# A change to a kernel

A Trainium2 kernel in raw Bass. Each change is traced through the code before it is run; then its result is given, and at the end why.

## The inputs

From the reference program:

~~~python
D_MODEL = 1024
BATCH = 1
SEQ = 512
DEPTH = 1
DEC_BATCH = 8
DEC_SEQ = 1
PAST_LEN = 1024
PAGE_SIZE = 128
N_GROUPS = 3
GROUP_WINDOWS = (128, 512, 2048)
GROUP_DILATIONS = (1, 4, 16)
HEADS_PER_GROUP = 8
HEAD_DIM = 64
ATTN_WIDTH = HEADS_PER_GROUP * HEAD_DIM
QKV_WIDTH = N_GROUPS * ATTN_WIDTH
CONV_CH = D_MODEL
CONV_WIDTH = 31
D_FF = 4 * D_MODEL
BLOCK = 128
IN_WIDTH = 3 * QKV_WIDTH + 2 * CONV_CH + 2 * D_MODEL
EPS = 1e-6
ATTN_SCALE = 1.0 / math.sqrt(HEAD_DIM)
kernel_name = "dilated_swa_conformer_conv_gated_hybrid_step"
_drawn_inputs = setup_inputs
def setup_inputs(seed: int = 0) -> dict:
    key = jax.random.key(seed)
    ks = jax.random.split(key, 24)
    f32 = jnp.float32
    nrm = lambda k, shape, scale: jax.random.normal(k, shape, f32) * scale
    inp = {}
    inp['x_prompt'] = nrm(ks[0], (BATCH, SEQ, D_MODEL), 1.0)
    inp['x_sample'] = nrm(ks[1], (DEC_BATCH, DEC_SEQ, D_MODEL), 1.0)
    for g in range(N_GROUPS):
        lb = min(GROUP_WINDOWS[g], PAST_LEN)
        shape = (DEPTH, DEC_BATCH, lb, HEADS_PER_GROUP, HEAD_DIM)
        inp['cache_k%d' % (g + 1)] = nrm(ks[2 + 2 * g], shape, 1.0)
        inp['cache_v%d' % (g + 1)] = nrm(ks[3 + 2 * g], shape, 1.0)
    inp['state_conv'] = nrm(ks[8], (DEPTH, DEC_BATCH, CONV_WIDTH - 1, CONV_CH), 0.5)
    inp['norm1_g'] = 1.0 + nrm(ks[9], (DEPTH, D_MODEL), 0.05)
    inp['w_in'] = nrm(ks[10], (DEPTH, D_MODEL, IN_WIDTH), D_MODEL ** -0.5)
    inp['q_norm_g'] = 1.0 + nrm(ks[11], (DEPTH, N_GROUPS, HEAD_DIM), 0.05)
    inp['k_norm_g'] = 1.0 + nrm(ks[12], (DEPTH, N_GROUPS, HEAD_DIM), 0.05)
    inp['conv_w'] = nrm(ks[13], (DEPTH, CONV_WIDTH, CONV_CH), CONV_WIDTH ** -0.5)
    inp['conv_b'] = nrm(ks[14], (DEPTH, CONV_CH), 0.01)
    inp['conv_ln_g'] = 1.0 + nrm(ks[15], (DEPTH, CONV_CH), 0.05)
    inp['conv_ln_b'] = nrm(ks[16], (DEPTH, CONV_CH), 0.01)
    inp['w_attn_out'] = nrm(ks[17], (DEPTH, ATTN_WIDTH, D_MODEL), ATTN_WIDTH ** -0.5)
    inp['w_conv_out'] = nrm(ks[18], (DEPTH, CONV_CH, D_MODEL), CONV_CH ** -0.5)
    inp['w_o'] = nrm(ks[19], (DEPTH, D_MODEL, D_MODEL), D_MODEL ** -0.5)
    inp['norm2_g'] = 1.0 + nrm(ks[20], (DEPTH, D_MODEL), 0.05)
    inp['w_ff1'] = nrm(ks[21], (DEPTH, D_MODEL, D_FF), D_MODEL ** -0.5)
    inp['w_ff2'] = nrm(ks[22], (DEPTH, D_FF, D_MODEL), D_FF ** -0.5)
    return inp
def setup_inputs(seed=0):
    import zlib
    import numpy as np
    out = dict(_drawn_inputs(seed))
    spreads = {}
    factors = {'q_norm_g': 8.0, 'conv_b': 8.0, 'conv_ln_g': 2.84, 'conv_ln_b': 8.0}
    for name, (base, spread) in spreads.items():
        noise = np.random.default_rng([zlib.crc32(name.encode()), seed]).standard_normal(out[name].shape)
        drawn = base * np.exp(spread * noise) if base else spread * noise
        out[name] = __import__('jax').numpy.asarray(drawn.astype(out[name].dtype))
    for name, factor in factors.items():
        out[name] = (out[name] * factor).astype(out[name].dtype)
    return out
~~~

## The kernel

This version passes the check below. Parts that the changes do not touch are left out, as marked.

~~~python
from contextlib import ExitStack
import concourse.bass as bass
from concourse import mybir
F32 = mybir.dt.float32
F32R = mybir.dt.float32r
I32 = mybir.dt.int32
ALU = mybir.AluOpType
ACT = mybir.ActivationFunctionType
AX = mybir.AxisListType
P = 128
D = 1024
KT = D // P
TP = 512
NB = TP // P
TS = 8
T = TP + TS
HT = T // 2
G = 3
HEADS = 8
E = 64
AW = HEADS * E
CW = 31
EPS = 1e-6
BIG = 1e30
HIGHEST = 3e38
RES = 4
RJ = TP // RES
DIL = (1, 4, 16)
CACHE = (128, 512, 1024)
SROWS = (128, 128, 67)
SKEYS = sum(SROWS)
COL_Q, COL_K, COL_V = 0, G * AW, 2 * G * AW
COL_GA = 3 * G * AW
COL_GB = COL_GA + D
COL_GATE_A = COL_GB + D
COL_GATE_C = COL_GATE_A + D
U_GLU = 0
U_QKV = U_GLU + 16
PER_T = 9 + 2
U_CGATE = U_QKV + 4 * PER_T
U_COUT = U_CGATE + 8
U_AOUT = U_COUT + 8
U_WO = U_AOUT + 4
U_FF = U_WO + 8
GLU_TAPS = 8
SQ_TREE = ((0, 1, 2, 0), (2, 3, 4, 0), (0, 2, 0, 2), (4, 5, 6, 0), (6, 7, 8, 0), (4, 6, 0, 5), (0, 4, 0, 6))
GATE_PARTS = ((2, 2), (2, 1), (2, 1), (1, 1))
TB_PER_T = 28
TAP_SLOTS = (1, 0, 0, 3, 3, 3, 4, 4, 7, 3, 4, 4, 4, 6)
def conv_schedule():
    taps = [(tile, tap) for tap in range(GLU_TAPS, CW) for tile in range(2)]
    cuts, at = [], 0
    for n in TAP_SLOTS:
        cuts.append(taps[at:at + n])
        at += n
    assert at >= len(taps)
    return cuts
def build_step(nc, x_prompt, x_sample, cache_k1, cache_v1, cache_k2, cache_v2, cache_k3, cache_v3,
# ... lines 59 to 65 left out
    def rows(a):
        return a[0].rearrange("b r h e -> b r (h e)")
    ctx = ExitStack()
    with ctx:
        def sem(name):
            return ctx.enter_context(nc.semaphore(name))
        BASE = 16512
        def place(name, shape, dt, at):
            size = 4
            for n in shape[1:]:
                size *= n
            at = (at + 31) // 32 * 32
            return nc.alloc_sbuf_tensor_at(name, shape, dt, offset=BASE + at), at + size
# ... lines 79 to 88 left out
        ident, pos = place("ident", [P, P], F32, pos)
# ... lines 90 to 98 left out
        NCV = CW + 4
# ... lines 100 to 103 left out
        s_small, pos = place("s_small", [P, 16], F32, pos)
# ... lines 105 to 109 left out
        UW = CW - 1 + T
# ... lines 111 to 114 left out
        QR = pos
# ... lines 116 to 123 left out
        state_sum, at = place("state_sum", [P, E], F32, at)
# ... lines 125 to 129 left out
        TQ = TP + G * TS
# ... lines 131 to 143 left out
        GEND = QR + 4 * 17656
# ... lines 145 to 153 left out
        SAMPLE_END = at
# ... lines 155 to 157 left out
        KB = at
# ... lines 159 to 166 left out
        GA = at
        gate_a, at = place("gate_a", [P, KT, T], F32, at)
        s_prob, at = place("s_prob", [TS * HEADS, SKEYS], F32, at)
# ... lines 170 to 172 left out
        SMALL = at
# ... lines 174 to 210 left out
        ps = ctx.enter_context(nc.psum_tensor("ps", [P, 8, 512], F32))
        SC_COL = 300
        def x_psum(i):
            if i < NB:
                return ps[:, 2 * i:2 * i + 2, :].rearrange("p h (k c) -> p (h k) c", k=4)
            return ps[:, 4, 0:KT * TS].rearrange("p (k c) -> p k c", k=KT)
        def pair(n):
            return ps[:, 2 * n:2 * n + 2, 0:HT]
        def halves(a):
            return a.rearrange("p (h c) -> p h c", h=2)
        gate_rows = nc.dram_tensor("gate_rows", [P, KT, T], F32).ap()
        scratch = nc.dram_tensor("new_qkv", [3, G * TS, AW], F32).ap()
        stat_store = nc.dram_tensor("stat_store", [4 * HEADS, 4, P], F32).ap()
        row_in = mask[0:32, :].rearrange("p (a c) -> p a c", a=4)
        def by_residue(a):
            return a.rearrange("p (r j) -> p j r", r=RES)
# ... lines 227 to 233 left out
        chan_in = sem("chan_in")
# ... lines 235 to 251 left out
        glu_sig_done = sem("glu_sig_done")
        u_done = sem("u_done")
        tap_done = sem("tap_done")
        sconv = sem("sconv")
# ... lines 256 to 315 left out
        s_exp = sem("s_exp")
        s_rs = sem("s_rs")
        s_pn = sem("s_pn")
# ... lines 319 to 362 left out
            def load(a, b, it, src, dst=None):
                sp.wait_ge(split_done, at_(a + 1, b, it))
                sp.dma_start(w_raw[a % 2][:, :, :] if dst is None else dst, src).then_inc(raw_full[a % 2], 16)
            def copy_rows(g, which, b, part=0, parts=1):
                src = rows((cache_k, cache_v)[which][g])
                dst = rows((sk, sv)[which][g])
                n = CACHE[g] - 1 if g < 2 else CACHE[g]
                skip = CACHE[g] - n
                r0, r1 = part * n // parts, (part + 1) * n // parts
                sp.dma_start(dst[bass.ds(b, 1), r0:r1, :], src[bass.ds(b, 1), skip + r0:skip + r1, :]).then_inc(copies, 16)
# ... lines 373 to 433 left out
        def qkv_pair(pe, unit, tt, t2):
            def cnt(per_t, n):
                return at_(per_t * t2 + n, 2 * per_t, tt)
            tb = [0]
            def bank():
                n = tb[0]
                tb[0] += 1
                pe.wait_ge(tb_free, cnt(TB_PER_T, n + 1))
                return 6 + n % 2
            def project(i):
                if i == 0:
                    if t2 or tt:
                        pe.wait_ge(exp_done, cnt(16, 0))
                elif i == 1:
                    pe.wait_ge(o_norm, cnt(2, 2))
                elif i == 2:
                    pe.wait_ge(gate_copied, cnt(2, 2))
                else:
                    pe.wait_ge(norm_done, cnt(6, i - 2))
                unit(U_QKV + PER_T * t2 + i, 2 * PER_T, tt, pair(i % 3), x_high, x_low).then_inc(unit_done, 1)
            gate_at = [0]
            def gate_parts(count):
                for _ in range(count):
                    f, k = gate_at[0] // KT, gate_at[0] % KT
                    gate_at[0] += 1
                    if k == 0:
                        pe.wait_ge(gate_copied, cnt(2, f + 2))
                    mm = unit(U_QKV + PER_T * t2 + 9 + f, 2 * PER_T, tt, pair(2), x_high, x_low, part=k)
                    if k == KT - 1:
                        mm.then_inc(unit_done, 1)
            def sums(i):
                pe.wait_ge(sq_split, cnt(6, i + 1))
                for h in range(2):
                    nb = bank()
                    for part in (sq_high, sq_low):
                        mm = pe.matmul(ps[:, nb, 0:HT], head_ones_r[:, :], part[:, i % 2, h * HT:(h + 1) * HT],
                                       start=part is sq_high, stop=part is sq_low)
                mm.then_inc(tb_full, 2)
            def kv_transposes(src):
                nb = bank()
                for blk in range(NB):
                    mm = pe.transpose(ps[:, nb, blk * P:(blk + 1) * P], src[:, blk * P:(blk + 1) * P], ident[:, :])
                mm.then_inc(tb_full, 1)
            def new_transposes():
                nb = bank()
                for n, rows_of in enumerate((qk[:, 0, TP:TQ], qk[:, G, TP:TQ], v_feat[:, 0, TP:TQ])):
                    mm = pe.transpose(ps[0:G * TS, nb, n * P:(n + 1) * P], rows_of, ident[:, :])
                mm.then_inc(tb_full, 1)
# ... lines 482 to 495 left out
            def turn(s):
                for hh in range(2):
                    pe.wait_ge(exp_done, cnt(16, 4 * s + 2 * hh + 2))
                    nb = bank()
                    for n in range(0 if s else 1, 4):
                        mm = pe.transpose(ps[:, nb, n * P:(n + 1) * P], probs[:, hh, n * P:(n + 1) * P], ident[:, :])
                    mm.then_inc(tb_full, 1)
            def attend(s):
                pe.wait_ge(tb_free, cnt(TB_PER_T, tb[0] + 2))
                here = slice(s * P, (s + 1) * P)
                for n, kb, g, nb, first, last in ((0, s - 1, 0, 2, True, False), (1, s, 0, 2, s == 0, True),
                                                  (2, s, 1, 3, True, False), (3, s, 2, 3, False, True)):
                    if kb < 0:
                        continue
                    for hh in range(2):
                        hp = slice(hh * E, (hh + 1) * E)
                        mm = pe.matmul(ps[hp, nb, here], v_tok[:, kb, g, hp], probs_t[:, hh, n * P:(n + 1) * P], start=first, stop=last)
                return mm
            for i in range(8):
                if i == 2:
                    pe.wait_ge(u_done, 8 + 2)
                project(i)
                if 1 <= i <= 6:
# ... lines 519 to 537 left out
            for s in range(NB):
# ... lines 539 to 543 left out
                if s + 1 == NB:
                    mm.then_inc(o_done, 1)
                    nb = bank()
                    pe.transpose(ps[0:32, nb, 0:P], stat[:, :], ident[:, :]).then_inc(tb_full, 1)
                gate_parts(GATE_PARTS[s][1])
            assert tb[0] == TB_PER_T and gate_at[0] == 2 * KT
        @block.tensor
        def _(pe):
            def unit(a, b, it, out, high, low, ready=None, k0=0, first=True, last=True, cols=None, part=None, hs=(0, 1)):
                if not part:
                    pe.wait_ge(split_done, at_(a + 1 + 2, b, it))
                wh, wl = w_high[a % 2], w_low[a % 2]
                nk = KT
                if cols is not None:
                    nk = 4
                    wh = wh[:, :, :].rearrange("p k n -> p (k n)").rearrange("p (k n) -> p k n", k=4)
                    wl = wl[:, :, :].rearrange("p k n -> p (k n)").rearrange("p (k n) -> p k n", k=4)
                for k in (range(nk) if part is None else (part,)):
                    if ready is not None:
                        ready(k)
                    n0 = 0 if cols is None else cols
                    for n, (w, x) in enumerate(((wh, high), (wh, low), (wl, high))):
                        for h in hs:
                            mm = pe.matmul(out[:, h, :], w[:, k, n0:n0 + P], x[:, k0 + k, h * HT:(h + 1) * HT],
                                           start=(first and k == 0 and n == 0), stop=(last and k == nk - 1 and n == 2))
                return mm
            pe.wait_ge(consts, 1)
            def x_transposes(i):
                n = P if i < NB else TS
                pe.wait_ge(x_scaled, i + 1)
                if i == NB:
                    pe.wait_ge(x_low_done, 3)
                for k in range(KT):
                    out = ps[:, 2 * i + k // 4, (k % 4) * P:(k % 4) * P + n] if i < NB else ps[:, 4, k * TS:(k + 1) * TS]
                    mm = pe.transpose(out, xn_tok[0:n, i % 2, k * P:(k + 1) * P], ident[0:n, 0:n])
                mm.then_inc(x_tr, 1)
            def warm(count):
                for n in range(count):
                    pe.transpose(ps[:, 7, 0:P], ident[:, :], ident[:, :])
# ... lines 583 to 586 left out
            warm(8)
            x_transposes(2)
            warm(18)
            pe.wait_ge(x_low_done, 3)
            unit(U_GLU, 0, 0, pair(0), x_high, x_low, hs=(0,))
            x_transposes(3)
            x_transposes(4)
            unit(U_GLU + 1, 0, 0, pair(1), x_high, x_low, hs=(0,))
            pe.wait_ge(x_low_done, 5)
            unit(U_GLU, 0, 0, pair(0), x_high, x_low, hs=(1,)).then_inc(unit_done, 1)
            pe.wait_ge(chan_in, 16 * 5)
            for k in range(KT):
                mm = pe.transpose(ps[:, 5, k * NCV:(k + 1) * NCV], chan_rows[:, k * P:(k + 1) * P], ident[0:NCV, 0:NCV])
            mm.then_inc(chan_tr, 1)
            unit(U_GLU + 1, 0, 0, pair(1), x_high, x_low, hs=(1,)).then_inc(unit_done, 1)
            pe.wait_ge(chan_done, 1)
            unit(U_GLU + 2, 0, 0, pair(2), x_high, x_low).then_inc(unit_done, 1)
            unit(U_GLU + 3, 0, 0, pair(3), x_high, x_low).then_inc(unit_done, 1)
            with pe.Fori(1, 3) as it:
                for j in range(4):
                    pe.wait_ge(u_done, at_(j // 2 + 1, 2, it))
                    unit(U_GLU + j, 4, it, pair(j), x_high, x_low).then_inc(unit_done, 1)
            for j in range(4):
                pe.wait_ge(u_done, j // 2 + 1 + 2 * 3)
                if j == 2:
                    pe.wait_ge(sconv, 2)
                    by_parity = ident[:, :].rearrange("p (n o) -> p n o", o=2)
                    for o in range(2):
                        mm = pe.matmul(ps[o * E:(o + 1) * E, 7, SC_COL:SC_COL + KT * TS], state_sum[:, :], by_parity[:, :, o], start=True, stop=True)
                    mm.then_inc(sconv, 1)
                unit(U_GLU + 12 + j, 0, 0, pair(j), x_high, x_low).then_inc(unit_done, 1)
            pe.wait_ge(u_done, 7 + 2)
            pe.wait_ge(head_ones_done, 1)
            for tt in range(2):
                for t2 in range(2):
                    qkv_pair(pe, unit, tt, t2)
            def tile(n, b, it):
                pe.wait_ge(tile_free, at_(n + 1, b, it))
                return pair(n % 2)
            pe.wait_ge(exp_done, 4 * 16)
            for j in range(8):
                if j == 1:
                    pe.wait_ge(o_norm, 2 + 8)
                unit(U_CGATE + j, 0, 0, tile(j, 0, 0), x_high, x_low).then_inc(unit_done, 1)
                if j == 0:
                    pe.wait_ge(gate_copied, 2 + 8)
                    pe.wait_ge(c_summed, 1 + KT)
                    for h in range(2):
                        for odd in range(2):
                            mm = pe.matmul(ps[:, 4 + h, 0:HT], ones[:, :], c_sum[:, odd, h * HT:(h + 1) * HT], start=odd == 0, stop=odd == 1)
                    mm.then_inc(mean_done, 1)
                if j == 1:
                    pe.wait_ge(tb_free, 2 + 4 * TB_PER_T)
                    for k in range(KT):
                        mm = pe.transpose(ps[0:CW - 1 + TS, 6 + k // 4, (k % 4) * P:(k % 4 + 1) * P],
                                          u_in[:, k, TP:UW], ident[:, :])
# ... lines 643 to 658 left out
                if j == 6:
                    pe.wait_ge(s_pn, 1)
                    at = 0
                    for g in range(G):
# ... lines 663 to 666 left out
            for j in range(8):
                unit(U_COUT + j, 0, 0, tile(8 + j, 0, 0), c_high, c_low,
                     ready=(lambda k: pe.wait_ge(c_low_done, k + 1)) if j == 0 else None).then_inc(unit_done, 1)
                if j == 1:
                    pe.wait_ge(s_ptc, 2)
# ... lines 672 to 698 left out
            for j in range(4):
                for c in range(2):
# ... lines 701 to 705 left out
                    mm = unit(U_AOUT + j, 0, 0, pair(n % 3), o_high, o_low, cols=c * P,
                              ready=(lambda k: pe.wait_ge(o_low_done, 1)) if n == 0 else None)
                    mm.then_inc(unit_done if c else half_done, 1)
                if j == 0:
# ... lines 710 to 721 left out
            with pe.Fori(0, 2) as it:
                for j in range(4):
                    unit(U_WO + j, 4, it, tile(24 + j, 4, it), c_high, c_low,
                         ready=(lambda k: pe.wait_ge(m_low, k + 1)) if j == 0 else None).then_inc(unit_done, 1)
            for c in range(2):
                base = U_FF + 32 * c
                tiles = 32 + 24 * c
                if c == 0:
                    for j in range(4):
                        unit(base + j, 0, 0, tile(tiles + j, 0, 0), x_high, x_low,
                             ready=(lambda k: pe.wait_ge(hn_low, k + 1)) if j == 0 else None).then_inc(unit_done, 1)
                        if j == 0:
                            pe.wait_ge(hss_sum, KT + 2)
# ... lines 735 to 741 left out
                def ff2(it):
                    for j in range(4):
                        n = j // 2
                        if j % 2 == 0:
                            out = tile(tiles + 16 + n, 2, it)
                        mm = unit(base + 16 + j, 4, it, out, hid_high, hid_low, k0=8 * (j % 2), first=(j % 2 == 0), last=(j % 2 == 1),
                                  ready=(lambda k: pe.wait_ge(hid_lo, 16 * c + 8 * (j % 2) + k + 1)) if n == 0 else None)
                        mm.then_inc(unit_done, 1)
                def y_transposes(n, b, it):
                    pe.wait_ge(tile_free, at_(tiles + 16 + n + 1 + 2, b, it))
                    pe.wait_ge(y_copied, at_(n + 1, b, it))
                    for blk in range(NB):
                        pe.transpose(ps[:, 4 + n % 2, blk * P:(blk + 1) * P], y_feat[:, n % 2, blk * P:(blk + 1) * P], ident[:, :])
                    pe.transpose(ps[0:TS, 6 + n % 2, 0:P], y_feat[:, n % 2, TP:T], ident[:, :]).then_inc(y_tr, 1)
                if c == 0:
                    with pe.Fori(0, 4) as it:
                        ff2(it)
                else:
                    def ff2_last(b, it, with_prev):
                        for j in range(4):
                            n = j // 2
                            if j % 2 == 0:
                                out = tile(tiles + 16 + n, b, it)
                            mm = unit(base + 16 + j, 2 * b, it, out, hid_high, hid_low, k0=8 * (j % 2), first=(j % 2 == 0), last=(j % 2 == 1),
                                      ready=(lambda k: pe.wait_ge(hid_lo, 16 * c + 8 * (j % 2) + k + 1)) if n == 0 else None)
                            mm.then_inc(unit_done, 1)
                            if j == 2:
                                y_transposes(0, b, it)
                            if j == 0 and with_prev:
                                y_transposes(-1, b, it)
# ... lines 772 to 775 left out
        def ln_silu(act, k):
            act.wait_ge(ln_scaled, k + 1)
            act.activation(conv[:, k, :], conv[:, k, :], ACT.Silu, scale=chan[:, k, C_LNG:C_LNG + 1],
                           bias=chan[:, k, C_LNB:C_LNB + 1]).then_inc(silu_done, 1)
            act.wait_ge(silu_done, k + 1)
            act.activation(c_high[:, k, :], conv[:, k, :], ACT.Copy).then_inc(c_high_done, 1)
        def act_pair(act, cast, done, tt, t2):
            def cnt(per_t, n):
                return at_(per_t * t2 + n, 2 * per_t, tt)
            def next_cast(i):
                cast(U_QKV + PER_T * t2 + i + 2, 2 * PER_T, tt)
            tb = [0]
            def copy_bank(dst, np_, ncols, view=None):
                n = tb[0]
                tb[0] += 1
                act.wait_ge(tb_full, cnt(TB_PER_T, n + 1))
                src = ps[0:np_, 6 + n % 2, 0:ncols]
                if view:
                    src = src.rearrange("p (b c) -> p b c", c=P)
                return act.activation(dst, src, ACT.Copy)
            def root(i):
                tb[0] += 2
                act.wait_ge(tb_full, cnt(TB_PER_T, tb[0]))
                act.activation(halves(rstd[:, i % 2, :]), ps[:, 6:8, 0:HT], ACT.Ln, scale=1.0 / E, bias=eps_col[:, :]).then_inc(tb_free, 2)
                act.wait_ge(tb_free, cnt(TB_PER_T, tb[0] + 2))
                act.activation(rstd[:, i % 2, :], rstd[:, i % 2, :], ACT.Exp, scale=-0.5).then_inc(rs_done, 1)
            for i in range(9):
                if i == 8:
                    act.wait_ge(rows_free, cnt(1, 1))
                    copy_bank(k_tok[:, :, 0, :], P, 512, True).then_inc(tb_free, 1)
                    copy_bank(k_tok[:, :, 1, :], P, 512, True).then_inc(tb_free, 1)
                if i < 8:
                    next_cast(i)
# ... lines 809 to 827 left out
            def exponent(s, parts=range(4)):
                for n in parts:
                    hh, y = n // 2, n % 2
                    c0, c1 = (2 * P, 4 * P) if y else (0 if s else P, 2 * P)
                    col = y * 8 + hh * 4 + s
                    if y == 0:
                        act.wait_ge(max_done, cnt(16, 4 * s + 2 * hh + 2))
                    act.activation(probs[:, hh, c0:c1], ps[:, hh, c0:c1], ACT.Exp, scale=-1.0, bias=stat[:, col:col + 1],
                                   accum_out=stat[:, 16 + col:17 + col]).then_inc(exp_done, 1)
            def gate_copy(f):
                next_cast(9 + f)
                act.activation(halves(gate_stage[:, f, :]), pair(2), ACT.Copy).then_inc(gate_copied, 1)
# ... lines 840 to 864 left out
            def cast(a, b, it):
                act.wait_ge(raw_full[a % 2], at_(16 * (a // 2 + 1), 8 * b, it))
                act.wait_ge(unit_done, at_(a + 1, b, it))
                act.activation(w_high[a % 2][:, :, :], w_raw[a % 2][:, :, :], ACT.Copy).then_inc(cast_done, 1)
            def done(a, b, it):
                act.wait_ge(unit_done, at_(a + 1 + 2, b, it))
# ... lines 871 to 873 left out
            def x_square(i):
                n = P if i < NB else TS
                act.wait_ge(x_in[i], 16)
                if i:
                    act.wait_ge(x_sq, i)
                act.activation(junk[0:n, :], x_tok[0:n, i, :], ACT.Square, accum_out=x_ss[0:n, i:i + 1]).then_inc(x_sq, 1)
                act.wait_ge(x_var, i + 1)
                act.activation(x_rstd[:, i:i + 1], x_rstd[:, i:i + 1], ACT.Sqrt).then_inc(x_sd, 1)
            def x_round(i):
                n = P if i < NB else TS
                act.wait_ge(x_tr, i + 1)
                act.activation(x_high[:, :, i * P:i * P + n], x_psum(i), ACT.Copy).then_inc(x_high_done, 1)
# ... lines 886 to 912 left out
            def ln_square(k):
                act.wait_ge(centred, k + 1)
                act.activation(ln_sq[:, k, :], conv[:, k, :], ACT.Square).then_inc(csq_done, 1)
# ... lines 916 to 1007 left out
                    def y_copy(n):
                        act.wait_ge(y_tr, n + 1)
                        if n >= 2:
                            act.wait_ge(y_out[n % 2], 32 * (n // 2))
                        act.activation(y_tok[:, n % 2, :, :].rearrange("p b c -> p (b c)"), ps[:, 4 + n % 2, :], ACT.Copy).then_inc(y_half, 1)
                        act.activation(ys_tok[:, n % 2, :], ps[0:TS, 6 + n % 2, 0:P], ACT.Copy).then_inc(y_copied, 1)
# ... lines 1014 to 1019 left out
        def x_part(dve, i):
            n = P if i < NB else TS
            dve.wait_ge(x_high_done, i + 1)
            dve.tensor_tensor(x_low[:, :, i * P:i * P + n], x_psum(i),
                              x_high[:, :, i * P:i * P + n].bitcast(F32), ALU.subtract).then_inc(x_low_done, 1)
        def tap(dve, n, k, before):
            dst = conv[:, bass.ds(n, 1), 0:TP].rearrange("p o c -> p (o c)")
            src = u_in[:, bass.ds(n, 1), k:k + TP].rearrange("p o c -> p (o c)")
            w = chan[:, bass.ds(n, 1), k:k + 1].rearrange("p o c -> p (o c)")
            if k == 0:
                dve.tensor_scalar(dst, src, w, chan[:, bass.ds(n, 1), C_BIAS:C_BIAS + 1].rearrange("p o c -> p (o c)"),
                                  ALU.mult, ALU.add).then_inc(tap_done, 1)
            else:
                dve.wait_ge(tap_done, before)
                dve.scalar_tensor_tensor(dst, src, w, dst, ALU.mult, ALU.add).then_inc(tap_done, 1)
        def c_part(dve, k):
            dve.wait_ge(c_high_done, k + 1)
            dve.tensor_tensor(c_low[:, k, :], conv[:, k, :], c_high[:, k, :].bitcast(F32), ALU.subtract).then_inc(c_low_done, 1)
        def dve_pair(dve, split, tt, t2, glu_taps):
            def cnt(per_t, n):
                return at_(per_t * t2 + n, 2 * per_t, tt)
            t = 2 * tt + t2
            def dots(t, step):
# ... lines 1043 to 1048 left out
                if step != 1:
                    dve.wait_ge(k2_in if step else k01_in, 32 * (t + 1))
                    dve.wait_ge(q2_in if step else q01_in, 32 * (t + 1))
                    dve.tensor_tensor(keys, keys, queries, ALU.mult).then_inc(kq_done, 1)
                if step:
                    dve.wait_ge(kq_done, 2 * t + step)
# ... lines 1055 to 1059 left out
            def taps(slot):
                for tile, k in cuts[slot]:
                    n = tt * 4 + 2 * t2 + tile
                    before = at_(8 * GLU_TAPS + per_t * t2 + made[0] - 1, 2 * per_t, tt)
                    tap(dve, n, k, before)
                    made[0] += 1
            def norm(i):
                dve.wait_ge(rs_done, cnt(6, i + 1))
                gain = qk_gain[:, i:i + 1]
                if i % G == 0:
                    dve.scalar_tensor_tensor(halves(qk[:, i, 0:T]), pair(i % 3), gain, halves(rstd[:, i % 2, :]),
                                             ALU.mult, ALU.mult).then_inc(norm_done, 1)
                else:
                    n, to, rs = 2 * (i % 3), by_residue(qk[:, i, 0:TP]), rstd[:, i % 2, :]
# ... lines 1074 to 1077 left out
                    dve.scalar_tensor_tensor(qk[:, i - i % G, TP + i % G * TS:TP + (i % G + 1) * TS], ps[:, n + 1, TP - HT:HT], gain, rs[:, TP:T],
                                             ALU.mult, ALU.mult).then_inc(norm_done, 1)
            for i in range(8):
                split(U_QKV + PER_T * t2 + i + 2, 2 * PER_T, tt)
# ... lines 1082 to 1095 left out
            def maximum(s):
                dve.wait_ge(scores, cnt(4, s + 1))
                dve.memset(s_small[:, 2:3], 0.0)
                for n in range(4):
                    hh, y = n // 2, n % 2
                    c0, c1 = (2 * P, 4 * P) if y else (0 if s else P, 2 * P)
                    col = y * 8 + hh * 4 + s
                    dve.tensor_tensor_reduce(ps[:, hh, c0:c1], ps[:, hh, c0:c1], mask[:, c0:c1], 1.0,
                                             HIGHEST, ALU.add, ALU.min, stat[:, col:col + 1]).then_inc(max_done, 1)
# ... lines 1105 to 1118 left out
        def _(dve):
            def split(a, b, it):
                dve.wait_ge(cast_done, at_(a + 1, b, it))
                dve.tensor_tensor(w_low[a % 2][:, :, :], w_raw[a % 2][:, :, :], w_high[a % 2][:, :, :].bitcast(F32),
                                  ALU.subtract).then_inc(split_done, 1)
            def done(a, b, it):
                dve.wait_ge(unit_done, at_(a + 1 + 2, b, it))
            for i, (s, n) in enumerate(((split_done, 2), (unit_done, 2), (tile_free, 2), (tb_free, 2),
                                        (o_norm, 2), (u_done, 2), (y_copied, 2), (rows_free, 1))):
                dve.memset(credit[:, i:i + 1], 0.0).then_inc(s, n)
            dve.memset(s_small[:, 3:4], 0.0).then_inc(gate_copied, 2)
            dve.memset(s_small[:, 0:1], 0.0).then_inc(hid_done, 2)
            dve.memset(s_small[:, 1:2], 0.0).then_inc(hss_sum, 2)
            dve.memset(x_ss[:, :], 1.0).then_inc(dve_c, 1)
            dve.wait_ge(dve_c, 1)
            def x_variance(i):
                dve.wait_ge(x_sq, i + 1)
                dve.tensor_scalar(x_rstd[:, i:i + 1], x_ss[:, i:i + 1], 1.0 / D, EPS, ALU.mult, ALU.add).then_inc(x_var, 1)
            def x_scale(i):
                n = P if i < NB else TS
                if i >= 2:
                    dve.wait_ge(x_tr, i - 1)
                dve.scalar_tensor_tensor(xn_tok[0:n, i % 2, :], x_tok[0:n, i, :], x_rinv[0:n, i:i + 1], gain1[0:n, :],
                                         ALU.mult, ALU.mult).then_inc(x_scaled, 1)
            def x_inverse(i):
                x_variance(i)
                dve.wait_ge(x_sd, i + 1)
                dve.reciprocal(x_rinv[:, i:i + 1], x_rstd[:, i:i + 1]).then_inc(x_rs, 1)
                dve.wait_ge(x_rs, i + 1)
            x_inverse(0)
# ... lines 1149 to 1165 left out
            dve.wait_ge(qkg_in, 16 * 12)
            dve.tensor_scalar(qk_gain[:, 0:G], qk_gain[:, 0:G], -E ** -0.5, None, ALU.mult).then_inc(mask_done, 1)
            dve.wait_ge(chan_done, 1)
            dve.wait_ge(pool_c, 12)
            dve.tensor_copy(head_ones_r[:, :], head_ones[:, :]).then_inc(head_ones_done, 1)
            dve.wait_ge(sel_done, 1)
            for r in (0, 32):
                dve.tensor_copy(head_sel_r[r:r + 32, :, :], head_sel[:, :, :]).then_inc(head_sel_done, 1)
            dve.tensor_scalar(dist_mod[:, :], dist[:, :], DIL[2] // DIL[1] - 1, None, ALU.bitwise_and).then_inc(mask_done, 1)
            dve.wait_ge(mask_done, 2)
            dve.tensor_scalar(mod_mask[:, :], dist_mod[:, :], 0.0, BIG, ALU.is_gt, ALU.mult).then_inc(mask_done, 1)
            dve.wait_ge(mask_done, 3)
            dve.tensor_tensor(mask[:, 3 * P:4 * P], mod_mask[:, :], mask[:, 2 * P:3 * P], ALU.max).then_inc(mask_done, 1)
            dve.tensor_reduce(quarter[:, :], ident[0:32, 0:32].rearrange("p (h b) -> p b h", b=NB), AX.X, ALU.add).then_inc(mask_done, 1)
            dve.wait_ge(mask_done, 5)
            sc = conv[:, :, TP:T]
            last_b = bass.AP(chan, CW - 1, [[KT * NCV, P], [NCV, KT], [0, TS]])
            bias_b = bass.AP(chan, C_BIAS, [[KT * NCV, P], [NCV, KT], [0, TS]])
            HALF = GLU_TAPS // 2
            def glu_taps(slot):
                first = slot * GLU_TAPS - HALF if slot else 0
                tiles = [(n, k0) for n, k0 in ((slot, 0), (slot - 1, HALF)) if 0 <= n < KT]
                for i in range(HALF):
                    for c, (n, k0) in enumerate(tiles):
                        tap(dve, n, k0 + i, first + len(tiles) * (i - 1) + c + 1)
            for u in range(16):
                split(U_GLU + u + 2, 0, 0)
                n = u // 2
                if u % 2:
                    dve.wait_ge(glu_sig_done, n + 1)
                    dve.tensor_tensor(halves(u_in[:, n, CW - 1:UW]), pair(u % 4 - 1), halves(glu_sig[:, n % 2, :]), ALU.mult).then_inc(u_done, 1)
                    dve.wait_ge(u_done, n + 1 + 2)
                    glu_taps(n)
                if u == 11:
                    dve.wait_ge(sconv, 1)
                    dve.tensor_reduce(state_sum[:, :], state_rows[:, :, :].rearrange("p r e -> p e r"), AX.X, ALU.add).then_inc(sconv, 1)
            dve.tensor_tensor(glu_sig[:, 0, 0:64].rearrange("p (k b) -> p k b", k=KT), u_in[:, :, CW - 1 + TP:UW], last_b, ALU.mult).then_inc(sconv, 1)
            dve.wait_ge(sconv, 4)
            dve.tensor_tensor(sc, ps[:, 7, SC_COL:SC_COL + KT * TS].rearrange("p (b k) -> p k b", k=KT), bias_b, ALU.add).then_inc(sconv, 1)
            dve.wait_ge(sconv, 5)
            dve.tensor_tensor(sc, sc, glu_sig[:, 0, 0:64].rearrange("p (k b) -> p k b", k=KT), ALU.add).then_inc(sconv, 1)
            for tt in range(2):
                for t2 in range(2):
                    dve_pair(dve, split, tt, t2, glu_taps)
            for j in range(8):
                split(U_CGATE + j + 2, 0, 0)
                if j in (0, 1):
                    dve.wait_ge(mean_done, 1)
                    for k in range(4 * j, 4 * (j + 1)):
                        dve.tensor_tensor(halves(conv[:, k, :]), halves(conv[:, k, :]), ps[:, 4:6, 0:HT], ALU.subtract).then_inc(centred, 1)
                if j in (1, 2):
                    for n in range(4 * j - 4, 4 * j if j == 1 else 4 * j - 1):
                        a, b, need, made = SQ_TREE[n]
                        if need:
                            dve.wait_ge(csq_done, need)
                        if made:
                            dve.wait_ge(csq_sum, made)
                        dve.tensor_tensor(ln_sq[:, a, :], ln_sq[:, a, :], ln_sq[:, b, :], ALU.add).then_inc(csq_sum, 1)
                if j == 4:
                    dve.wait_ge(s_tr, 1)
                    dve.tensor_reduce(s_small[0:64, 4:5], ps[0:64, 4, 0:SKEYS], AX.X, ALU.min).then_inc(s_mx, 1)
                if j == 3:
                    dve.wait_ge(ln_rs, 1)
                if j in (3, 4):
                    for k in range(4 * (j - 3), 4 * (j - 2)):
                        dve.tensor_tensor(conv[:, k, :], conv[:, k, :], ln_rstd[:, :], ALU.mult).then_inc(ln_scaled, 1)
                if j >= 5:
                    dve.wait_ge(row_w_done, 1)
                    for k in range(3 * (j - 5), min(3 * (j - 4), KT)):
                        c_part(dve, k)
                if j == 2:
                    dve.wait_ge(ut_done, 1)
                    dve.wait_ge(rows_in, 16)
                    near, shift = row_in[:, 0, :], row_mix[:, 2, :].rearrange("p (j r) -> p j r", r=RES)
                    far_m, far_l = by_residue(row_in[:, 1, :]), by_residue(row_in[:, 3, :])
                    far_e = row_mix[:, 1, :].rearrange("p (j r) -> p j r", r=RES)
                    dve.tensor_tensor(shift, near.rearrange("p (j r) -> p j r", r=RES), far_m, ALU.min).then_inc(row_step, 1)
                    dve.wait_ge(row_step, 1)
                    dve.tensor_tensor(row_mix[:, 0, :], row_mix[:, 2, :], near, ALU.subtract).then_inc(row_step, 1)
                    dve.tensor_tensor(far_e, shift, far_m, ALU.subtract).then_inc(row_step, 1)
                if j == 4:
                    dve.wait_ge(row_exp, 1)
                    total = row_mix[:, 2, :]
                    dve.tensor_tensor(total.rearrange("p (j r) -> p j r", r=RES), far_e, far_l, ALU.mult).then_inc(row_step, 1)
                    dve.tensor_tensor(row_mix[:, 3, :], row_mix[:, 0, :], row_in[:, 2, :], ALU.mult).then_inc(row_step, 1)
                    dve.wait_ge(row_step, 5)
                    dve.tensor_tensor(total, total, row_mix[:, 3, :], ALU.add).then_inc(row_step, 1)
                    dve.wait_ge(row_step, 6)
                    dve.reciprocal(total, total).then_inc(row_step, 1)
                    dve.wait_ge(row_step, 7)
                    for b in range(NB):
                        for y in range(2):
                            w = dve.scalar_tensor_tensor(row_w[:, y, b, :], row_mix[:, y, :], quarter[:, b:b + 1], total, ALU.mult, ALU.mult)
                    w.then_inc(row_w_done, 1)
                if j == 5:
                    dve.wait_ge(s_exp, 1)
                    dve.reciprocal(s_small[0:64, 7:8], s_small[0:64, 6:7]).then_inc(s_rs, 1)
                    dve.wait_ge(s_rs, 1)
                    dve.tensor_scalar(s_prob[:, :], s_prob[:, :], s_small[0:64, 7:8], None, ALU.mult).then_inc(s_pn, 1)
                if j == 5:
                    dve.wait_ge(conv_out, 32)
                    dve.memset(s_prob_t[:, :, :, :], 0.0).then_inc(s_zero, 1)
            for j in range(8):
                if j == 0:
                    dve.wait_ge(tile_free, 8 + 2)
                split(U_COUT + j + 2, 0, 0)
                if j == 0:
                    flat = row_w[:, :, :, :].rearrange("p y b c -> p y (b c)")
                    dve.wait_ge(c_low_done, 2)
                    dve.tensor_copy(row_w_r[0:32, :, :], flat).then_inc(row_w_split, 1)
                    dve.wait_ge(row_w_split, 1)
                    dve.tensor_tensor(row_w_r[32:64, :, :], flat, row_w_r[0:32, :, :].bitcast(F32), ALU.subtract).then_inc(row_w_split, 1)
                done(U_COUT + j, 0, 0)
                gc = halves(gate_c[:, j, :])
                dve.wait_ge(gate_full, j + 1)
                dve.tensor_tensor(gc, pair(j % 2), gc, ALU.mult).then_inc(tile_free, 1)
                if 1 <= j <= NB:
                    p = j - 1
                    near, away = attn[:, p, 0:TP], far[p % 2][:, p // 2, :]
                    dve.wait_ge(w_spread, j)
                    dve.tensor_tensor(near, near, ps[:, 6, :], ALU.mult).then_inc(row_step, 1)
                    dve.tensor_tensor(away, away, ps[:, 7, :], ALU.mult).then_inc(row_step, 1)
                    dve.wait_ge(row_step, 7 + 2 * j)
                    dve.tensor_tensor(near, near, away, ALU.add).then_inc(mixed, 1)
# ... lines 1290 to 1295 left out
            for j in range(4):
                for n in (2 * j, 2 * j + 1):
# ... lines 1298 to 1301 left out
                    else:
                        dve.wait_ge(half_done, j + 1)
                    dve.tensor_tensor(ga, pair(n % 3), ga, ALU.mult).then_inc(tile_free, 1)
                split(U_AOUT + j + 2, 0, 0)
                for n in (2 * j, 2 * j + 1):
                    dve.wait_ge(m_high, n + 1)
                    dve.tensor_tensor(c_low[:, n, :], gate_a[:, n, :], c_high[:, n, :].bitcast(F32), ALU.subtract).then_inc(m_low, 1)
            with dve.Fori(0, 2) as it:
                for j in range(4):
# ... lines 1311 to 1318 left out
                    dve.scalar_tensor_tensor(x_low[:, n, :].rearrange("p o c -> p (o c)"), h_feat[:, n, :].rearrange("p o c -> p (o c)"),
                                             chan[:, n, C_N2:C_N2 + 1].rearrange("p o c -> p (o c)"),
                                             x_high[:, n, :].bitcast(F32).rearrange("p o c -> p (o c)"), ALU.mult, ALU.subtract).then_inc(hn_low, 1)
            for c in range(2):
                base = U_FF + 32 * c
                def ff1(b, it):
                    for j in range(4):
                        split(base + j + 2, b, it)
                        if c == 0 and b == 0 and j == 0:
                            dve.wait_ge(hss_done, 1)
                            dve.tensor_scalar(halves(h_rs2[:, :]), ps[:, 4:6, 0:HT], EPS, None, ALU.add).then_inc(h_rs, 1)
                            dve.wait_ge(h_rs, 1)
                            dve.reciprocal(h_rs2[:, :], h_rs2[:, :]).then_inc(h_rs, 1)
                            dve.wait_ge(h_rs, 2)
                        dve.wait_ge(rsq_done, at_(16 * c + j + 1, b, it))
                        dve.tensor_tensor(hid[:, j % 2, :], relu[:, j % 2, :], h_rs2[:, :], ALU.mult).then_inc(hid_done, 1)
                        dve.wait_ge(hid_hi, at_(16 * c + j + 1, b, it))
                        n = bass.ds(it * b + j, 1)
# ... lines 1337 to 1361 left out
        def _(pool):
            made = [0]
            def link(ins):
                made[0] += 1
                ins.then_inc(pool_c, 1)
                pool.wait_ge(pool_c, made[0])
# ... lines 1368 to 1374 left out
            pool.memset(ones[:, :], 1.0 / D).then_inc(consts, 1)
            link(pool.memset(head_ones[:, :], 0.0))
            link(pool.memset(head_ones[0:E, 0:E], 1.0))
            link(pool.memset(head_ones[E:P, E:P], 1.0))
            link(pool.memset(mask[:, :], 0.0))
            pool.memset(u_in[:, :, 0:CW - 1], 0.0).then_inc(pool_c, 1)
            pool.affine_select(out=mask[:, 0:P], in_=mask[:, 0:P], compare_op=ALU.is_ge, fill=BIG, base=0,
                               pattern=[[1, P]], channel_multiplier=-1).then_inc(pool_c, 1)
            for c0 in (P, 2 * P):
                pool.affine_select(out=mask[:, c0:c0 + P], in_=mask[:, c0:c0 + P], compare_op=ALU.is_ge, fill=BIG, base=0,
                                   pattern=[[-1, P]], channel_multiplier=1).then_inc(pool_c, 1)
            pool.iota(dist[:, :], pattern=[[-1, P]], base=P, channel_multiplier=1).then_inc(pool_c, 1)
            made[0] += 5
            for half in range(2):
                hp = slice(half * E, (half + 1) * E)
                for g in range(G):
                    pool.dma_start(qk_gain[hp, g:g + 1], q_norm_g[0, g].rearrange("(e o) -> e o", o=1)).then_inc(qkg_in, 16)
                    pool.dma_start(qk_gain[hp, G + g:G + g + 1], k_norm_g[0, g].rearrange("(e o) -> e o", o=1)).then_inc(qkg_in, 16)
            by_head_sel = head_sel[:, :, :].rearrange("p t (h e) -> p (t h) e", e=E)
            link(pool.memset(head_sel[:, :, :], 1.0))
            link(pool.affine_select(out=by_head_sel, in_=by_head_sel, compare_op=ALU.is_ge, fill=0.0, base=0,
                                    pattern=[[-NB, HEADS], [0, E]], channel_multiplier=1))
            pool.affine_select(out=by_head_sel, in_=by_head_sel, compare_op=ALU.is_ge, fill=0.0, base=NB - 1,
                               pattern=[[NB, HEADS], [0, E]], channel_multiplier=-1).then_inc(sel_done, 1)
            pool.wait_ge(chan_in, 16 * 5)
            for b in range(TS):
                pool.dma_start(state_rows[b * 16:(b + 1) * 16, :, :], state_conv[0, b].rearrange("r (q e) -> q r e", e=E)).then_inc(state_in, 16)
                pool.dma_start(tap_rows[b * 16:(b + 1) * 16, :, :], conv_w[0, 0:CW - 1].rearrange("r (q e) -> q r e", e=E)).then_inc(tap_rows_in, 16)
            pool.wait_ge(state_in, 16 * TS)
            pool.wait_ge(tap_rows_in, 16 * TS)
            pool.tensor_tensor(state_rows[:, :, :], state_rows[:, :, :], tap_rows[:, :, :], ALU.mult).then_inc(sconv, 1)
            def cache_tile(src, g):
                a = rows(src[g])
                if g == 0:
                    return a.rearrange("b r c -> r b c")
                d = DIL[g]
                return a.rearrange("b (r d) c -> r d b c", d=d)[:, 0, :, :]
            pool.wait_ge(sconv, 6)
            pool.memset(c_sum[:, :, :], 0.0).then_inc(c_summed, 1)
            qrow, krow, vrow = scratch[0], scratch[1], scratch[2]
            def by_group(a):
                return a.rearrange("(g b) c -> g b c", g=G)
            def load_keys(t):
                col = slice(t * P, (t + 1) * P)
                for g in range(2):
                    pool.dma_start(k01[:, g, :, :], cache_tile(cache_k, g)[:, :, col]).then_inc(k01_in, 16)
                pool.dma_start(k2[0:64, :, :], cache_tile(cache_k, 2)[:, :, col]).then_inc(k2_in, 16)
            def load_queries(t):
                at, step = qrow.offset + t * P, TS * AW
                for g in range(2):
                    pool.dma_start(q01[:, g, :, :], bass.AP(qrow.tensor, at + g * step, [[0, P], [AW, TS], [1, P]])).then_inc(q01_in, 16)
                pool.dma_start(q2[0:64, :, :], bass.AP(qrow.tensor, at + 2 * step, [[0, 64], [AW, TS], [1, P]])).then_inc(q2_in, 16)
                col = slice(t * P, (t + 1) * P)
                pool.dma_start(q2[64:67, :, :], by_group(qrow)[:, :, col]).then_inc(q2_in, 16)
                pool.dma_start(k2[64:67, :, :], by_group(krow)[:, :, col]).then_inc(k2_in, 16)
            def sum_channels(t):
                pool.wait_ge(tap_done, 8 * GLU_TAPS + 2 * (CW - GLU_TAPS) * (t + 1))
                pool.wait_ge(c_summed, 2 * t + 1)
                pool.tensor_tensor(pool_mark[:, 1:2], eps_col[:, :], eps_col[:, :], ALU.mult).then_inc(pool_c, 1)
                for odd in range(2):
                    pool.tensor_tensor(c_sum[:, odd, :], c_sum[:, odd, :], conv[:, bass.ds(t * 2 + odd, 1), :].rearrange("p o c -> p (o c)"),
                                       ALU.add).then_inc(c_summed, 1)
            load_keys(0)
            for t in range(4):
# ... lines 1439 to 1464 left out
                pool.wait_ge(stat_stored, 96 * t + 96)
                pool.tensor_tensor(pool_mark[:, 0:1], eps_col[:, :], eps_col[:, :], ALU.mult).then_inc(rows_free, 1)
                if t < 3:
                    pool.wait_ge(s_red, 2 * (t + 1))
# ... lines 1469 to 1511 left out
def at_(a, b=0, it=0):
    return a + b * it if b else a
_INS = ['x_prompt', 'x_sample', 'cache_k1', 'cache_v1', 'cache_k2', 'cache_v2', 'cache_k3', 'cache_v3', 'state_conv',
        'norm1_g', 'w_in', 'q_norm_g', 'k_norm_g', 'conv_w', 'conv_b', 'conv_ln_g', 'conv_ln_b', 'w_attn_out',
        'w_conv_out', 'w_o', 'norm2_g', 'w_ff1', 'w_ff2']
_OUTS = [(1, TP, D), (TS, 1, D),
# ... lines 1518 to 1521 left out
def kernel(**inputs):
# ... lines 1523 to 1528 left out
    for name in _INS:
        a = _np.ascontiguousarray(inputs[name])
        arrays[f"in_{name}_dram"] = a
        args.append(nc.dram_tensor(f"in_{name}_dram", a.shape, _mybir.dt.from_np(a.dtype), kind="ExternalInput").ap())
    for i, shape in enumerate(_OUTS):
        args.append(nc.dram_tensor(f"out_{i}_dram", shape, _mybir.dt.float32, kind="ExternalOutput").ap())
# ... lines 1535 to 1538 left out
~~~

## The check

Each version is built for the chip and then run in the instruction-level simulator with its race detector on. The run must end, and the outputs must be finite and agree with the reference within bounds. A version can fail by a data race, a semaphore race, a deadlock, NaN or inf, wrong values, a read of memory that it has not written, or a refusal by the build. The simulator fills memory that was never written with NaN and refuses most reads of bytes that still belong to an earlier tile.

## Change 1, to the kernel above

~~~diff
--- before.py
+++ after.py
@@ -608,7 +608,7 @@
                     unit(U_GLU + j, 4, it, pair(j), x_high, x_low).then_inc(unit_done, 1)
             for j in range(4):
                 pe.wait_ge(u_done, j // 2 + 1 + 2 * 3)
-                if j == 2:
+                if j == 3:
                     pe.wait_ge(sconv, 2)
                     by_parity = ident[:, :].rearrange("p (n o) -> p n o", o=2)
                     for o in range(2):
@@ -1229,6 +1229,11 @@
                 if j in (3, 4):
                     for k in range(4 * (j - 3), 4 * (j - 2)):
                         dve.tensor_tensor(conv[:, k, :], conv[:, k, :], ln_rstd[:, :], ALU.mult).then_inc(ln_scaled, 1)
+                if j == 5:
+                    dve.wait_ge(s_exp, 1)
+                    dve.reciprocal(s_small[0:64, 7:8], s_small[0:64, 6:7]).then_inc(s_rs, 1)
+                    dve.wait_ge(s_rs, 1)
+                    dve.tensor_scalar(s_prob[:, :], s_prob[:, :], s_small[0:64, 7:8], None, ALU.mult).then_inc(s_pn, 1)
                 if j >= 5:
                     dve.wait_ge(row_w_done, 1)
                     for k in range(3 * (j - 5), min(3 * (j - 4), KT)):
@@ -1257,11 +1262,6 @@
                         for y in range(2):
                             w = dve.scalar_tensor_tensor(row_w[:, y, b, :], row_mix[:, y, :], quarter[:, b:b + 1], total, ALU.mult, ALU.mult)
                     w.then_inc(row_w_done, 1)
-                if j == 5:
-                    dve.wait_ge(s_exp, 1)
-                    dve.reciprocal(s_small[0:64, 7:8], s_small[0:64, 6:7]).then_inc(s_rs, 1)
-                    dve.wait_ge(s_rs, 1)
-                    dve.tensor_scalar(s_prob[:, :], s_prob[:, :], s_small[0:64, 7:8], None, ALU.mult).then_inc(s_pn, 1)
                 if j == 5:
                     dve.wait_ge(conv_out, 32)
                     dve.memset(s_prob_t[:, :, :, :], 0.0).then_inc(s_zero, 1)
@@ -1396,8 +1396,9 @@
                                     pattern=[[-NB, HEADS], [0, E]], channel_multiplier=1))
             pool.affine_select(out=by_head_sel, in_=by_head_sel, compare_op=ALU.is_ge, fill=0.0, base=NB - 1,
                                pattern=[[NB, HEADS], [0, E]], channel_multiplier=-1).then_inc(sel_done, 1)
-            pool.wait_ge(chan_in, 16 * 5)
             for b in range(TS):
+                if b % 2 == 0:
+                    pool.wait_ge(u_done, b // 2 + 1 + 2)
                 pool.dma_start(state_rows[b * 16:(b + 1) * 16, :, :], state_conv[0, b].rearrange("r (q e) -> q r e", e=E)).then_inc(state_in, 16)
                 pool.dma_start(tap_rows[b * 16:(b + 1) * 16, :, :], conv_w[0, 0:CW - 1].rearrange("r (q e) -> q r e", e=E)).then_inc(tap_rows_in, 16)
             pool.wait_ge(state_in, 16 * TS)
~~~

### Trace

1. Hunks in order.
 - PE: the `state_sum` matmuls into `ps[:,7,300:364]`, with `pe.wait_ge(sconv, 2)` and the `sconv` increment, move from before unit 14 (`j == 2`) to before unit 15 (`j == 3`).
 - DVE, gate loop, j=5: the `s_exp` / `reciprocal` / `s_rs` / `tensor_scalar` / `s_pn` block is inserted ahead of `row_w_done` and `c_part(0..2)`.
 - DVE: the same block is deleted after the row-weight code.
 - Pool: `chan_in` 80 is dropped. Before b=0,2,4,6 there is `pool.wait_ge(u_done, b // 2 + 1 + 2)`, values 3,4,5,6, ahead of the `state_rows` and `tap_rows` DMAs.

2. Bank 7 at the new PE place. Does another engine still access it? `pair(3)` is banks 6 and 7; its previous user is unit 11. The wait at j=3 is `3//2 + 1 + 6 = 8`, the same value as at j=2. With the credit of 2, value 8 means the product for n=5 is complete, and that product waited for `glu_sig_done` 6, the sigmoid side of units 10 and 11. Unit 14 writes `pair(2)`, banks 4 and 5. Nothing printed reads bank 7 between these points.

3. Does unit 15 spoil the state result? It writes columns 0:260 of banks 6 and 7; the state uses 300:364. Its `start=True` clears written-bits across the bank but not data, as the Trainium skill's PSUM page says. Each state half is one start/stop matmul on its own 64 partitions, so no open accumulation is lost. The bits and data left behind match the old order, where unit 15 also followed.

4. DVE's read of bank 7 comes after the sixteen-unit loop, under `sconv` 4. The last product, u=15, needs unit 15, which PE issues after the state matmuls; PE matmuls complete in program order by the skill's TensorE page. No PE write to bank 7 overlaps that read: in `qkv_pair` banks 6 and 7 go through `bank()` and `tb_free`, and `pe.wait_ge(u_done, 8 + 2)` is unchanged. The first QKV unit targets `pair(0)`.

5. `sconv` by hand: Pool product 1, DVE reduction at u=11 gives 2, PE 3, DVE product with `last_b` 4, bias add 5, final add 6. Can the fourth increment satisfy PE's wait for 2? The fourth follows unit 15, and unit 15 follows the PE wait, so the wait sees only the first two. The wait for 4 needs all four earlier increments; the waits for 5 and 6 follow in order.

6. Pool wait cycle? `u_done` gets 2 from the credit memset, then one per n: 3 at u=1, 4 at u=3, 5 at u=5, 6 at u=7. DVE first needs Pool's product at u=11, through `dve.wait_ge(sconv, 1)`. By u=7 the value 6 exists, so all sixteen DMAs can issue, `state_in` and `tap_rows_in` reach 128, and Pool raises `sconv`. `sel_done` and `pool_c` 12, needed by earlier DVE code, are raised before the new waits. Pool's next work stood behind `sconv` 6 already.

7. What did `chan_in` 80 protect? PE transposes `chan_rows` after `chan_in` 80, then `chan_done` is awaited by DVE before its GLU loop. `u_done` 3 is incremented inside that loop, hence is later than both the loads and the transposes. Any storage shared with earlier loads is free no sooner under the old wait. All `u_done` increments come from DVE in its own order, so thresholds 3 to 6 name single increments. Later consumers remain behind `state_in` 128, `tap_rows_in` 128 and `sconv`. The layout of `state_rows` is left out.

8. Moved DVE block. Its inputs are `s_small[:,6:7]` and `s_prob`, covered by `s_exp`; `s_rs` 1 still separates reciprocal from use. The operands are unchanged. Can ACT's path to `s_exp` depend on something now later? The skipped items are a wait on `row_w_done`, raised at DVE j=4, and `c_part(0..2)`, raising `c_low_done`. The printed users of `c_low_done` are the PE at `U_COUT` and DVE in that loop, both later. `s_mx` and `ln_scaled` 8 come from j=4 and earlier, and `split` for j=5 still precedes the block. ACT's own `s_exp` code is left out.

9. Consumers: PE j=6 waits `s_pn` 1, now met sooner. The `s_prob_t` memset still follows both `c_part` calls and `conv_out` 32. `c_part` keeps its own wait on `c_high_done`, so losing the former position removes no guard.

10. Weighing: no failure follows from the printed lines. The riskiest change is the state matmul into bank 7 right before unit 15, closed by `pe.wait_ge(u_done, j // 2 + 1 + 2 * 3)` and the disjoint columns. Second is Pool's new dependency on DVE, closed by value 6 arriving at u=7, before u=11. The forecast is a pass, with hidden ACT code and placement as the residual risk.

Verdict before the run: it passes the check (chance of passing: 90 in 100).

### Result

The version passed the check. It also gave the right result on a Trainium2 chip.

## Why change 1 passed

A near version failed with a data race:

~~~text
PsumBankConflict: PSUM bank conflict (core 0): Activation READ(ps) and the earlier PE WRITE(ps) both use PSUM bank 7, partitions 0-31, and nothing orders them: the earlier instruction is PE instruction #877 and engine Activation is only synchronized with PE instructions through #876.
Prior Instruction I-2013 :  PE Matmult wait:S[sconv]>=2 out=[dt.float32@ps_set+3884:[[4096, 64], [1, 64]]] in=[dt.float32@ident_57_set:[[128, 128], [2, 64]], dt.float32@state_sum_85_set:[[64, 128], [1, 64]]] start_tensor_calc=True stop_tensor_calc=True tile_size=(128, 64) tile_position=(0, 0) 
[cut]
~~~

From that version to this one:

~~~diff
--- before.py
+++ after.py
@@ -609,10 +609,11 @@
             for j in range(4):
                 pe.wait_ge(u_done, j // 2 + 1 + 2 * 3)
+                if j == 3:
+                    pe.wait_ge(sconv, 2)
+                    by_parity = ident[:, :].rearrange("p (n o) -> p n o", o=2)
+                    for o in range(2):
+                        mm = pe.matmul(ps[o * E:(o + 1) * E, 7, SC_COL:SC_COL + KT * TS], state_sum[:, :], by_parity[:, :, o], start=True, stop=True)
+                    mm.then_inc(sconv, 1)
                 unit(U_GLU + 12 + j, 0, 0, pair(j), x_high, x_low).then_inc(unit_done, 1)
-            pe.wait_ge(sconv, 2)
-            by_parity = ident[:, :].rearrange("p (n o) -> p n o", o=2)
-            for o in range(2):
-                mm = pe.matmul(ps[o * E:(o + 1) * E, 7, SC_COL:SC_COL + KT * TS], state_sum[:, :], by_parity[:, :, o], start=True, stop=True)
-            mm.then_inc(sconv, 1)
             pe.wait_ge(u_done, 7 + 2)
             pe.wait_ge(head_ones_done, 1)
~~~

The risk is the `state_sum` matmul pair, which writes bank 7 at columns 300 to 363 while `pair(3)`, banks 6 and 7, also serves the GLU units.

Before the pair, `pe.wait_ge(u_done, j // 2 + 1 + 2 * 3)` is 8 at `j == 3`. With the credit of 2, that is the product n=5. That product waited for `glu_sig_done` 6, so Activation had likely finished with unit 11's bank 7; its lines are left out.

After the pair comes unit 15, whose last matmul carries `.then_inc(unit_done, 1)`. PE matmuls complete in program order (a skill page), so Activation's wait for that unit also covers the state matmuls.

The near version issued the pair after unit 15's `unit_done`. The message gives the rule: one bank, nothing orders the two. Activation was "only synchronized with PE instructions through #876", while #877 writes `ps_set+3884`, and 7 * 512 + 300 = 3884. Activation's read is not named; it is likely the sigmoid of unit 15. Disjoint columns do not help, since a conflict goes by bank and quadrant, as the PSUM skill page also says.

The trace in hindsight. The forecast was right. Steps 2 and 4 decided it, though they never stated that unit 15's `unit_done` must cover the state matmuls against Activation's read.
Step 4 is false where it closes the later writes with "banks 6 and 7 go through `bank()` and `tb_free`": the first two `bank()` calls wait for 1 and 2, which the credit of 2 meets. `u_done` 10 also precedes the bias read. Likely protection is work queued on DVE after `dve.wait_ge(sconv, 5)`; the deciding lines are left out.
Step 9 says "both `c_part` calls"; at j=5 there are three, k = 0, 1, 2.
Steps 2, 7 and 8 rested partly on left-out lines; the run settles those doubts for the simulator.

To carry over. When a small matmul moves within a PE stream into a bank that another engine reads, check that the reader of the earlier contents has finished and that the next semaphore increment the reader waits for comes after the moved write; disjoint columns order nothing.
